# A change to a kernel

A Trainium2 kernel in Tile. Each change is traced through the code before it is run; then its result is given, and at the end why.

## The inputs

From the reference program:

~~~python
D_MODEL = 1024
BATCH = 1
SEQ = 128
DEPTH = 1
DEC_BATCH = 1
DEC_SEQ = 2048
PAST_LEN = 128
GRID_W = 64
D_MIX = D_MODEL
A_W = D_MIX // 4
B_W = D_MIX // 4
B_GROUPS = 4
B_HD = B_W // B_GROUPS
CHUNK = 128
C_W = D_MIX // 2
C_HEADS = 8
C_HD = C_W // C_HEADS
WIN_ROWS = 8
WIN_COLS = 16
Q_BLOCK = WIN_COLS
K_BLOCK = 2 * WIN_COLS
N_COL_BLOCKS = GRID_W // Q_BLOCK
CONV_K = 3
ALPHA = (2 * DEPTH) ** 0.25
BETA = (8 * DEPTH) ** -0.25
ATTN_SCALE = C_HD ** -0.5
NEG_INF = -1e30
_BRANCH_WIDTHS = (A_W, A_W, A_W, A_W, B_W, B_W, B_W, C_W, C_W, C_W, C_W)
IN_W = sum(_BRANCH_WIDTHS)
SPLIT_POINTS = tuple(sum(_BRANCH_WIDTHS[:i + 1]) for i in range(len(_BRANCH_WIDTHS) - 1))
kernel_name = "hybrid_dit_conv_gmlp_natten_step"
_first_inputs = setup_inputs
_narrow_inputs = setup_inputs
~~~

The reference program's inputs, by name, type and shape:

~~~text
x_prompt: float32 [1, 128, 1024]
x_sample: float32 [1, 2048, 1024]
cache_k: float32 [1, 1, 128, 8, 64]
cache_v: float32 [1, 1, 128, 8, 64]
c: float32 [1, 1024]
c_ctx: float32 [1024]
w_ada: float32 [1, 1024, 3072]
b_ada: float32 [1, 3072]
w_in: float32 [1, 1024, 3840]
conv_w: float32 [1, 3, 256]
gmlp_ln_g: float32 [1, 256]
gmlp_ln_b: float32 [1, 256]
w_spatial: float32 [1, 4, 128, 128]
b_spatial: float32 [1, 4, 128]
rpb: float32 [1, 8, 15, 31]
w_out: float32 [1, 1024, 1024]
ln_g: float32 [1, 1024]
ln_b: float32 [1, 1024]
~~~

## The kernel

This version passes the check below. Parts that the changes do not touch are left out, as marked.

~~~python
from contextlib import ExitStack
import numpy as np
import concourse.bass as bass
import concourse.tile as tile
import concourse.bass_isa as bass_isa
from concourse import mybir
from concourse.masks import make_identity
from concourse._compat import with_exitstack
F32 = mybir.dt.float32
F32R = mybir.dt.float32r
F16 = mybir.dt.float16
BF16 = mybir.dt.bfloat16
I32 = mybir.dt.int32
AF = mybir.ActivationFunctionType
ALU = mybir.AluOpType
AX = mybir.AxisListType
PSUM = bass.MemoryType.PSUM
DRAM = bass.MemoryType.DRAM
P = 128
D = 1024
KB = 8
LAT = 2048
CTX = 128
TOK = LAT + CTX
NT = TOK // P
HEADS = 8
ALPHA = 2.0 ** 0.25
EPS = 1e-5
TILES = [(0, 512), (512, 512), (1024, 512), (1536, 512), (2048, 128)]
# ... lines 30 to 35 stand in the diff
RSL = 767
RSP = 1008
RB_ROW0 = [0, 4, 12, 20]
RB_NROW = [11, 15, 15, 12]
COL0 = [0, 8, 24, 32]
UNITS = [(rb, j) for rb in range(4) for j in range(4)]
MASK_OFF = [0, 3 * 352, 3 * (352 + 480)]
MASK_N = 3 * (352 + 480 + 384)
def window_masks():
    import ml_dtypes
    m = np.full((P, MASK_N), -1e30, np.float32)
    for rb, rk in ((0, 0), (1, 1), (3, 2)):
        for j, jk in ((0, 0), (1, 1), (3, 2)):
            for q in range(P):
                r, c = rb * 8 + q // 16, j * 16 + q % 16
                r0 = min(max(r - 4, 0), 24)
                c0 = min(max(c - 8, 0), 48)
# ... lines 53 to 58 left out
def hybrid_step(ctx: ExitStack, tc: tile.TileContext, x_prompt, x_sample, cache_k, cache_v, c, c_ctx,
                w_ada, b_ada, w_in, conv_w, gln_g, gln_b, w_sp, b_sp, rpb, w_out, ln_g, ln_b, masks,
                y_prompt, y_sample, new_k, new_v):
    nc = tc.nc
    V, S, G, PE, SP = nc.vector, nc.scalar, nc.gpsimd, nc.tensor, nc.sync
    def open_pool(name, bufs=1, **kw):
        g = tc.tile_pool(name=name, bufs=bufs, **kw)
        return g, g.__enter__()
    def close_pool(g):
        g.__exit__(None, None, None)
    ctx.enter_context(tc.manual_schedule())
    dram = ctx.enter_context(tc.tile_pool(name="scr", bufs=1, space=DRAM))
    rp_d = dram.tile([HEADS, RP], F32, name="rp_d")
    rs_d = dram.tile([HEADS, P, RSP], F32, name="rs_d")
    v_d = dram.tile([LAT, 4, 256], F16, name="v_d")
    y_d = dram.tile([8, P, TOK], F32, name="y_d")
    g_d = dram.tile([4, D], F32, name="g_d")
    cons = ctx.enter_context(tc.tile_pool(name="cons", bufs=1, side="left"))
    wr = ctx.enter_context(tc.tile_pool(name="wr", bufs=3, side="left"))
    wst = ctx.enter_context(tc.tile_pool(name="wst", bufs=1, side="left"))
    brA = ctx.enter_context(tc.tile_pool(name="brA", bufs=1, side="left"))
    tmpA = ctx.enter_context(tc.tile_pool(name="tmpA", bufs=1, side="left"))
    yst = ctx.enter_context(tc.tile_pool(name="yst", bufs=2, side="left"))
    ident = cons.tile([P, P], F32, name="ident")
    make_identity(nc, ident)
    scal = cons.tile([P, 320], F32, name="scal")
    ncol = [0]
    def col(n=1):
        i = ncol[0]
# ... lines 88 to 95 stand in the diff
        V.tensor_scalar(out=inv, in0=b, scalar1=2.0 ** -14, scalar2=None, op0=ALU.mult)
        V.reciprocal(out=s, in_=inv)
        return s, inv
    def mul(*xs, const=None):
        o = col()
        if len(xs) == 1:
            V.tensor_scalar(out=o, in0=xs[0], scalar1=const, scalar2=None, op0=ALU.mult)
        else:
            V.tensor_scalar(out=o, in0=xs[0], scalar1=xs[1], scalar2=1.0 if const is None else const,
                            op0=ALU.mult, op1=ALU.mult)
        return o
    def all_max(x, n=1):
        o = col(n)
        G.partition_all_reduce(o, x, P, bass_isa.ReduceOp.absmax)
        return o
    def rsqrt(v, y, t):
        V.tensor_scalar(out=t.bitcast(I32), in0=v.bitcast(I32), scalar1=1, scalar2=None,
                        op0=ALU.logical_shift_right)
        V.tensor_scalar(out=y.bitcast(I32), in0=t.bitcast(I32), scalar1=-1, scalar2=0x5F3759DF,
                        op0=ALU.mult, op1=ALU.add)
        for _ in range(3):
            V.tensor_tensor(out=t, in0=y, in1=y, op=ALU.mult)
            V.scalar_tensor_tensor(out=t, in0=t, scalar=-0.5, in1=v, op0=ALU.mult, op1=ALU.mult)
            V.scalar_tensor_tensor(out=y, in0=t, scalar=1.5, in1=y, op0=ALU.add, op1=ALU.mult)
    def w_dma(pool, c0, n, tag):
# ... lines 121 to 133 stand in the diff
            G.tensor_tensor(out=w[:, 1], in0=st, in1=w[:, 0], op=ALU.subtract)
# ... lines 135 to 147 stand in the diff
    def x_load(i):
# ... lines 149 to 171 stand in the diff
    SP.dma_start(out=sc[:, :, 1], in_=c_ctx.rearrange("(k p) -> p k", p=P))
    bt = modp.tile([16, P], F32, name="bt")
    SP.dma_start(out=bt, in_=b_ada[0, 0:2 * D].rearrange("(b p) -> b p", p=P))
    S.activation(out=sct, in_=sc, func=AF.Tanh, scale=0.5)
    V.tensor_scalar(out=sct, in0=sct, scalar1=0.5, scalar2=0.5, op0=ALU.mult, op1=ALU.add)
    V.tensor_tensor(out=sc, in0=sc, in1=sct, op=ALU.mult)
    sc4 = cons.tile([P, KB, 4], F32R, name="sc4")
# ... lines 179 to 240 stand in the diff
    mm = all_max(mm, 2)
    b1, b2 = col(), col()
# ... lines 243 to 274 stand in the diff
            S.activation(out=hf[:, a], in_=tp[:, a], func=AF.Identity, scale=modT[:, 8 + k, m:m + 1],
                         bias=modT[:, k, m:m + 1])
        hv = hf[:, 0:g * n].rearrange("p (g n) -> p g n", g=g)
        hi = h_hi[:, k0:k0 + g, t0:t0 + n]
        V.tensor_copy(hi, hv)
        G.tensor_tensor(out=h_lo[:, k0:k0 + g, t0:t0 + n], in0=hv, in1=hi, op=ALU.subtract)
    side = []
    acc = [0.0]
    period = [1e9]
    def tick(ns):
        if not side:
            return
        acc[0] += ns
        while side and acc[0] >= period[0]:
            acc[0] -= period[0]
            side.pop(0)()
    def flush():
        while side:
            side.pop(0)()
    def proj(ps, w, mov, n):
        for k in range(KB):
            for i, (a, b) in enumerate(((0, h_hi), (0, h_lo), (1, h_hi))):
                PE.matmul(out=ps, lhsT=w[:, a, k, :], rhs=mov(b, k), start=(k == 0 and i == 0),
                          stop=(k == KB - 1 and i == 2))
                tick(n / 2.4)
    def nat(t0, n):
        return lambda b, k: b[:, k, t0:t0 + n]
    def tokproj(ps, w, i):
        for k in range(KB):
            for q, (a, b) in enumerate(((h_hi, 0), (h_hi, 1), (h_lo, 0))):
                PE.matmul(out=ps, lhsT=a[:, k, i * P:(i + 1) * P], rhs=w[:, b, k, :],
                          start=(k == 0 and q == 0), stop=(k == KB - 1 and q == 2))
                tick(256 / 2.4)
    def gate(ps, wd, n, pool, nm):
        th = pool.tile([P, 512], F32, name=nm, tag=nm)
        S.activation(out=th[:, :n], in_=ps, func=AF.Tanh, scale=wd["ch"])
        V.scalar_tensor_tensor(out=th[:, :n], in0=th[:, :n], scalar=1.0, in1=ps, op0=ALU.add, op1=ALU.mult)
        return th
    wV = []
    def dma_wv(p):
        wV.append(w_dma(brA, VV0 + 256 * p, 256, "z"))
    def split_wv(p):
        w_split(wV[p], xp.tile([P, 2, KB, 256], F16, name="wV", tag="wB", bufs=4), False)
        w_scale(wV[p])
    jobs = []
    for hp in range(4):
        jobs += [("q", hp, Q0 + P * hp), ("k", hp, K0 + P * hp), ("gc", hp, GC + P * hp)]
        cb = hp // 2
        if hp % 2 == 0:
            jobs += [("xa", cb, XA + P * cb), ("ca", cb, CA + P * cb)]
        else:
            jobs += [("ba", cb, BA + P * cb), ("ga", cb, GA + P * cb)]
    wj = {}
    def job_dma(n):
        if n < len(jobs):
            wj[n] = w_dma(wst, jobs[n][2], P, "wstage")
    def job_max(n):
        if n < len(jobs):
            w_max(wj[n])
    def job_split(n):
# ... lines 335 to 382 stand in the diff
            for i in range(n // P):
                for g in range(2):
                    PE.matmul(out=sps[64 * g:64 * g + 64, i * P:(i + 1) * P],
                              lhsT=vln[i][:, cb * P + 64 * g:cb * P + 64 * g + 64],
                              rhs=wspT[:, 2 * cb + g, :], start=True, stop=True)
            yb = yst.tile([P, 512], F32, name="yb", tag="yst")
            for i in range(n // P):
                V.tensor_tensor(out=yb[:, i * P:(i + 1) * P], in0=sps[:, i * P:(i + 1) * P], in1=bsb[:, cb, :], op=ALU.add)
            V.scalar_tensor_tensor(out=yb[:, :n], in0=yb[:, :n], scalar=wB["g%d" % cb]["cu"], in1=ug[:, cb, :n],
# ... lines 392 to 443 stand in the diff
            G.tensor_scalar(out=vl, in0=vl, scalar1=mv[:, i, 2:3], scalar2=mv[:, i, 3:4], op0=ALU.mult, op1=ALU.add)
# ... lines 445 to 452 stand in the diff
            proj(ups[:, :n], wug["u"][:, :, :, cb * P:cb * P + P], nat(t0, n), n)
            gps = bps.tile([P, 512], F32, name="gps", tag="pj", bufs=3)
# ... lines 455 to 493 stand in the diff
    def bound(am):
        b = col()
        V.tensor_scalar(out=b, in0=am, scalar1=b2, scalar2=1.02, op0=ALU.mult, op1=ALU.mult)
# ... lines 497 to 503 stand in the diff
        hv = v_ctx[:, 2 * p:2 * p + 2, :]
        cvs = cv_sb[:, 256 * p:256 * p + 256].rearrange("t (a b) -> t a b", a=2)
        S.activation(out=hv[:, :, 0:P], in_=cvs, func=AF.Copy, scale=s_v)
        V.scalar_tensor_tensor(out=hv[:, :, P:256], in0=cvs, scalar=s_v, in1=hv[:, :, 0:P], op0=ALU.mult, op1=ALU.subtract)
    prep_v(0)
    prep_v(1)
    for p in range(2):
        cv = wV[p]["cv"]
        for i in range(NT):
            if p == 0 and i == 1:
                spatial(*pend.pop())
            vps = bps.tile([P, 256], F32, name="vvps", tag="vps")
            tokproj(vps, wV[p]["w"], i)
            if i < NT - 1:
                vt = xp.tile([P, 2, 256], F16, name="vt", bufs=3)
            else:
                vt = v_pr[:, 2 * p:2 * p + 2, :]
            pv2 = vps.rearrange("t (a b) -> t a b", a=2)
            S.activation(out=vt[:, :, 0:P], in_=pv2, func=AF.Copy, scale=cv)
            V.scalar_tensor_tensor(out=vt[:, :, P:256], in0=pv2, scalar=cv, in1=vt[:, :, 0:P], op0=ALU.mult, op1=ALU.subtract)
            if i < NT - 1:
                SP.dma_start(out=v_d[i * P:(i + 1) * P, 2 * p:2 * p + 2, :], in_=vt)
            else:
                nv = xp.tile([P, 256], F32, name="nv", tag="hf", bufs=2)
                S.activation(out=nv, in_=vps, func=AF.Copy, scale=wV[p]["c"])
                SP.dma_start(out=new_v[0, 0, :, 4 * p:4 * p + 4, :].rearrange("t h d -> t (h d)"), in_=nv)
    flush()
    close_pool(pg)
    close_pool(xg)
    ag, ap = open_pool("attn", side="right")
    pg, aps = open_pool("aps", bufs=1, space=PSUM)
    QS = ap.tile([P, 2, TOK], F16, name="QS")
    KH = ap.tile([P, 2, TOK + CTX], F16, name="KH")
    KL = ap.tile([P, 2, TOK + CTX], F16, name="KL")
    VW = ap.tile([P, 8, 4, 256], F16, name="VW")
    sgc = ap.tile([P, TOK], F32, name="sgc")
    TB = ap.tile([P, 4, 608], F32, name="TB")
    PH = ap.tile([P, 3, 2 * 640], F16, name="PH")
    msk = ap.tile([P, MASK_N], BF16, name="msk")
    SP.dma_start(out=msk, in_=masks)
    G.memset(TB, 0.0)
    G.memset(PH, 0.0)
    z = brA.tile([P, 2180], F32, name="z", tag="z")
    G.memset(z, 0.0)
    def zr(t0, n):
        o = 1 if t0 < LAT else 2
        return z[:, t0 + o:t0 + o + n]
    def unit_view(b, k, rb):
        return b[:, k, rb * 512:(rb + 1) * 512].rearrange("p (r j c) -> p j r c", r=8, j=4)
    def qmov(t0, n):
        if t0 < LAT:
            return lambda b, k: unit_view(b, k, t0 // 512)
        return nat(t0, n)
# ... lines 557 to 569 left out
    def scale_raw(sig):
        for h in range(2):
            G.tensor_scalar(out=raws[h], in0=raws[h], scalar1=sig, scalar2=1.0, op0=ALU.mult, op1=ALU.mult)
# ... lines 573 to 575 left out
    def make_tables(u):
# ... lines 577 to 584 left out
        for h in range(2):
            G.tensor_tensor(out=TB[:, tslot(u) + h, P:P + n], in0=raws[h][:, off:off + n],
                            in1=msk[:, mo:mo + n], op=ALU.add)
    class Attn:
# ... lines 589 to 609 left out
        def scores(self, u):
# ... lines 611 to 630 left out
            for h in range(2):
# ... lines 632 to 638 left out
                else:
                    V.tensor_reduce(out=sm[:, 0:1], in_=s, op=ALU.max, axis=AX.X)
                    src = s
                V.tensor_scalar(out=sm[:, 1:2], in0=sm[:, 0:1], scalar1=st_["isig"], scalar2=-1.0, op0=ALU.mult, op1=ALU.mult)
                S.activation(out=pt[:, :P + n], in_=src, func=AF.Exp, bias=sm[:, 1:2], scale=st_["isig"], accum_out=sm[:, 2:3])
                out.append((pt, sm, n))
            self.p[u] = out
        def split(self, u):
            pr = self.p.pop(u)
# ... lines 648 to 652 left out
            for pt, sm, n in pr:
                S.activation(out=pt[:, :P + n], in_=pt[:, :P + n], func=AF.Copy, scale=sm[:, 3:4])
            ts = []
            for pt, sm, n in pr:
# ... lines 657 to 661 left out
                G.tensor_tensor(out=lo, in0=pt[:, :P + n], in1=hi, op=ALU.subtract)
                t = ap.tile([P, 10, P], F16, name="ptr", bufs=4)
                SP.dma_start_transpose(out=t[:, 0:2 * w // P, :], in_=PH[:, b, 0:2 * w])
                ts.append(t)
            self.pt[u] = (ts, w // P, n)
        def values(self, u):
            t, nch, n = self.pt.pop(u)
            hp = self.hp
            o = aps.tile([P, P], F32, name="o", tag="o")
            for ch in range(nch):
                if ch == 0:
                    vt, kk = (v_ctx if u < 16 else v_pr)[:, hp, :], P
                else:
                    rb, j = UNITS[u]
                    vt, kk = VW[:, RB_ROW0[rb] // 4 + ch - 1, j, :], min(P, n - (ch - 1) * P)
                for i, (a, b) in enumerate(((0, 0), (0, 1), (1, 0))):
                    for h in range(2):
                        PE.matmul(out=o[64 * h:64 * h + 64, :], lhsT=vt[0:kk, a * P + 64 * h:a * P + 64 * h + 64],
                                  rhs=t[h][0:kk, b * nch + ch, :], start=(ch == 0 and i == 0),
                                  stop=(ch == nch - 1 and i == 2))
# ... lines 682 to 690 left out
            else:
                ys = yst.tile([P, P], F32, name="yp", tag="yst")
                V.scalar_tensor_tensor(out=ys, in0=o, scalar=st_["cpv"], in1=sgc[:, LAT:TOK], op0=ALU.mult, op1=ALU.mult)
                SP.dma_start(out=y_d[4 + hp, :, LAT:TOK], in_=ys)
    post = {}
    def open_out():
        close_pool(ag)
        post["og"], post["op"] = open_pool("outp", side="right")
        post["wo"] = post["op"].tile([P, 2, KB, D], F32R, name="wo")
        wo_dma(0)
        wo_dma(1)
    def wo_dma(k):
        if k < KB:
            post[k] = post["op"].tile([P, D], F32, name="wos", tag="wos", bufs=2)
            SP.dma_start(out=post[k], in_=w_out[0, k * P:(k + 1) * P, :])
    def wo_split(k):
        st = post.pop(k)
        wo = post["wo"]
        S.activation(out=wo[:, 0, k, :], in_=st, func=AF.Copy)
        V.tensor_tensor(out=wo[:, 1, k, :], in0=st, in1=wo[:, 0, k, :].bitcast(F32), op=ALU.subtract)
        wo_dma(k + 2)
    later = []
    cidx = 0
    while cidx < len(jobs):
        kind, idx, _ = jobs[cidx]
        wd = wj[cidx]
        w = wd["w"]
        if kind == "q":
            if idx == 0:
                load_raw(0)
                gather_v(0)
            s_q, inv_q = pow2(bound(wd["am"]), 1.0)
# ... lines 723 to 729 stand in the diff
            wd["ch"] = mul(wd["c"], const=0.5)
        if kind == "ba":
            wa_ = wj[cidx]
            wg_ = wj[cidx + 1]
            wg_["ch"] = mul(wg_["c"], const=0.5)
            cvts = {}
            def conv(ti):
                if ti >= len(TILES):
                    return
                t0, n = TILES[ti]
                zb = t0 + (0 if t0 < LAT else 1)
                ct = tmpA.tile([P, 512], F32, name="cvt", bufs=2)
                for q in range(3):
                    o = ct if q == 0 else tmpA.tile([P, 512], F32, name="c2")
                    G.tensor_scalar(out=o[:, :n], in0=z[:, zb + q:zb + q + n], scalar1=conv_sb[:, idx, q:q + 1], scalar2=1.0,
                                    op0=ALU.mult, op1=ALU.mult)
                    if q:
                        G.tensor_tensor(out=ct[:, :n], in0=ct[:, :n], in1=o[:, :n], op=ALU.add)
                cvts[ti] = ct
            conv(0)
        for ti, (t0, n) in enumerate(TILES):
            if kind == "ba":
                p1 = aps.tile([P, 512], F32, name="p1", tag="pj", bufs=PJ)
                proj(p1[:, :n], wa_["w"], nat(t0, n), n)
                cvt = cvts.pop(ti)
                conv(ti + 1)
                V.scalar_tensor_tensor(out=cvt[:, :n], in0=p1[:, :n], scalar=wa_["c"], in1=cvt[:, :n], op0=ALU.mult, op1=ALU.mult)
                p2 = aps.tile([P, 512], F32, name="p2", tag="pj", bufs=PJ)
                proj(p2[:, :n], wg_["w"], nat(t0, n), n)
                th = gate(p2[:, :n], wg_, n, tmpA, "th")
                ya = yst.tile([P, 512], F32, name="ya", tag="yst")
                V.scalar_tensor_tensor(out=ya[:, :n], in0=th[:, :n], scalar=wg_["ch"], in1=cvt[:, :n], op0=ALU.mult, op1=ALU.mult)
                SP.dma_start(out=y_d[idx, :, t0:t0 + n], in_=ya[:, :n])
                if ti == 0:
                    job_max(cidx + 2)
                elif ti == 1:
                    job_split(cidx + 2)
                    job_dma(cidx + 3)
                elif ti == 3:
                    job_max(cidx + 3)
                continue
            ps = aps.tile([P, 512], F32, name="pj", tag="pj", bufs=PJ)
            ps = ps[:, :n]
            mov = qmov(t0, n) if kind in ("q", "gc") else nat(t0, n)
            proj(ps, w, mov, n)
            if kind == "q":
                S.activation(out=QS[0:64, 0, t0:t0 + n], in_=ps[0:64], func=AF.Copy, scale=cq[0:64])
                S.activation(out=QS[64:128, 1, t0:t0 + n], in_=ps[64:128], func=AF.Copy, scale=cq[64:128])
                V.scalar_tensor_tensor(out=QS[64:128, 0, t0:t0 + n], in0=ps[0:64], scalar=cq[0:64],
                                       in1=QS[0:64, 0, t0:t0 + n], op0=ALU.mult, op1=ALU.subtract)
                V.scalar_tensor_tensor(out=QS[0:64, 1, t0:t0 + n], in0=ps[64:128], scalar=cq[64:128],
                                       in1=QS[64:128, 1, t0:t0 + n], op0=ALU.mult, op1=ALU.subtract)
            elif kind == "k":
                for h in range(2):
                    a = slice(64 * h, 64 * h + 64)
                    S.activation(out=KH[a, h, t0:t0 + n], in_=ps[a], func=AF.Copy, scale=ckk[a])
                    V.scalar_tensor_tensor(out=KL[a, h, t0:t0 + n], in0=ps[a], scalar=ckk[a], in1=KH[a, h, t0:t0 + n],
                                           op0=ALU.mult, op1=ALU.subtract)
                rng = {1: (0, 1024), 3: (1024, 2048)}.get(ti)
                if ti == 0:
                    cps = aps.tile([P, P], F32, name="cps", tag="o")
                    PE.transpose(cps, ckt, ident)
                    for h in range(2):
                        a = slice(64 * h, 64 * h + 64)
                        S.activation(out=KH[a, h, TOK:], in_=cps[a], func=AF.Copy, scale=s_k[a])
                        V.scalar_tensor_tensor(out=KL[a, h, TOK:], in0=cps[a], scalar=s_k[a], in1=KH[a, h, TOK:],
                                               op0=ALU.mult, op1=ALU.subtract)
                if ti == 4:
                    rng = (2048, TOK + CTX)
                    kp = tmpA.tile([P, P], F32, name="kp", tag="th")
                    S.activation(out=kp, in_=ps, func=AF.Copy, scale=wd["c"])
                    def put_k(kp=kp, idx=idx):
                        kps = aps.tile([P, P], F32, name="kps", tag="o")
                        PE.transpose(kps, kp, ident)
                        kpt = tmpA.tile([P, P], F32, name="kpt", tag="c2")
                        S.activation(out=kpt, in_=kps, func=AF.Copy)
                        SP.dma_start(out=new_k[0, 0, :, 2 * idx:2 * idx + 2, :].rearrange("t h d -> t (h d)"), in_=kpt)
                    later.append(put_k)
# ... lines 808 to 858 left out
    pg, ops = open_pool("ops", bufs=3, space=PSUM)
    gam = o2.tile([P, D], F32, name="gam")
    bet = o2.tile([P, D], F32, name="bet")
    SP.dma_start(out=gam, in_=ln_g[0:1, :].broadcast_to([P, D]))
    SP.dma_start(out=bet, in_=ln_b[0:1, :].broadcast_to([P, D]))
# ... lines 864 to 866 left out
        SP.dma_start(out=g_, in_=g_d[m:m + 1, :].broadcast_to([P, D]))
        g2 = o2.tile([P, D], F32, name="g2", tag="r", bufs=3)
        SP.dma_start(out=g2, in_=g_d[2 + m:3 + m, :].broadcast_to([P, D]))
        G.tensor_tensor(out=g_, in0=g_, in1=g2, op=ALU.add)
# ... lines 871 to 876 left out
        SP.dma_start(out=yf, in_=y_d[:, :, i * P:(i + 1) * P].rearrange("f p t -> p f t"))
        xts[i] = o2.tile([P, D], F32, name="xr", bufs=3)
        SP.dma_start(out=xts[i], in_=src_rows(i))
# ... lines 880 to 885 left out
        S.activation(out=yh[:, 0], in_=yf, func=AF.Copy)
        V.tensor_tensor(out=yh[:, 1], in0=yf, in1=yh[:, 0].bitcast(F32), op=ALU.subtract)
# ... lines 888 to 891 left out
    for i in range(NT):
        out_split(i + 1)
        out_load(i + 2)
        yh, xt = yhs.pop(i), xts.pop(i)
        ps = ops.tile([P, 2, 512], F32, name="ps")
# ... lines 897 to 902 left out
        st = o2.tile([P, 2, 6], F32, name="ost", bufs=2)
# ... lines 904 to 909 left out
        mv = o2.tile([P, 6], F32, name="omv", bufs=2)
        V.bn_aggr(out=mv[:, 0:2], in_=st)
        V.tensor_scalar(out=mv[:, 1:2], in0=mv[:, 1:2], scalar1=EPS, scalar2=None, op0=ALU.add)
        rsqrt(mv[:, 1:2], mv[:, 2:3], mv[:, 3:4])
        V.tensor_scalar(out=mv[:, 4:5], in0=mv[:, 0:1], scalar1=mv[:, 2:3], scalar2=-1.0, op0=ALU.mult, op1=ALU.mult)
        S.activation(out=r, in_=r, func=AF.Identity, scale=mv[:, 2:3], bias=mv[:, 4:5])
        G.tensor_tensor(out=r, in0=r, in1=gam, op=ALU.mult)
        G.tensor_tensor(out=r, in0=r, in1=bet, op=ALU.add)
        dst = y_sample[0, i * P:(i + 1) * P, :] if i < NT - 1 else y_prompt[0]
        SP.dma_start(out=dst, in_=r)
# ... lines 920 to 926 left out
def kernel(**inputs):
# ... lines 928 to 936 left out
    for name, a in vals.items():
        arrays[f"in_{name}_dram"] = a
        args.append(nc.dram_tensor(f"in_{name}_dram", a.shape, _mybir.dt.from_np(a.dtype), kind="ExternalInput").ap())
    for i, (shape, dtype) in enumerate(_OUTS):
        dt = _mybir.dt.from_np(_np.dtype(dtype))
        args.append(nc.dram_tensor(f"out_{i}_dram", shape, dt, kind="ExternalOutput").ap())
# ... lines 943 to 946 left out
~~~

## The check

Each version is built for the chip and then run in the instruction-level simulator with its race detector on. The run must end, and the outputs must be finite and agree with the reference within bounds. A version can fail by a data race, a semaphore race, a deadlock, NaN or inf, wrong values, a read of memory that it has not written, or a refusal by the build. The simulator fills memory that was never written with NaN and refuses most reads of bytes that still belong to an earlier tile. Tile gives a tile its slot at its first write; tiles of one tag take their slots in the order in which the code first writes them, while other ready work may be reordered; a deadlock over slots is found when the kernel is built.

## Change 1, to the kernel above

~~~diff
--- before.py
+++ after.py
@@ -30,6 +30,7 @@
 XA, BA, CA, GA, U0, V0, GB = 0, 256, 512, 768, 1024, 1280, 1536
 Q0, K0, VV0, GC = 1792, 2304, 2816, 3328
 PJ = 3
+WA_BUFS = 14
 PITCH = 32
 RP = 800
 RAWN = 528
@@ -88,8 +89,8 @@
         ncol[0] += n
         assert ncol[0] <= 320
         return scal[:, i:i + n]
-    def pow2(bound, floor):
-        b, inv, s = col(), col(), col()
+    def pow2(bound, floor, n=1):
+        b, inv, s = col(n), col(n), col(n)
         V.tensor_scalar(out=b, in0=bound, scalar1=floor, scalar2=None, op0=ALU.max)
         V.tensor_scalar(out=b.bitcast(I32), in0=b.bitcast(I32), scalar1=0x7F800000, scalar2=None,
                         op0=ALU.bitwise_and)
@@ -121,13 +122,16 @@
         st = pool.tile([P, KB, n], F32, name="wstage", tag=tag)
         SP.dma_start(out=st, in_=w_in[0, :, c0:c0 + n].rearrange("(k p) f -> p k f", p=P))
         return dict(st=st)
-    def w_max(d):
-        am = col()
-        V.tensor_reduce(out=am, in_=d["st"], op=ALU.max, apply_absolute_value=True, axis=AX.XY)
-        d["am"] = all_max(am)
+    def w_max(*ds):
+        am = col(len(ds))
+        for i, d in enumerate(ds):
+            V.tensor_reduce(out=am[:, i:i + 1], in_=d["st"], op=ALU.max, apply_absolute_value=True, axis=AX.XY)
+        am = all_max(am, len(ds))
+        s, inv = pow2(am, 1e-30, len(ds))
+        for i, d in enumerate(ds):
+            d["am"], d["s"], d["inv"] = am[:, i:i + 1], s[:, i:i + 1], inv[:, i:i + 1]
     def w_split(d, w, pool_engine):
-        s, inv = pow2(d["am"], 1e-30)
-        st = d.pop("st")
+        st, s = d.pop("st"), d["s"]
         if pool_engine:
             G.tensor_scalar(out=st, in0=st, scalar1=s, scalar2=1.0, op0=ALU.mult, op1=ALU.mult)
             S.activation(out=w[:, 0], in_=st, func=AF.Copy)
@@ -135,13 +139,13 @@
         else:
             S.activation(out=w[:, 0], in_=st, func=AF.Copy, scale=s)
             V.scalar_tensor_tensor(out=w[:, 1], in0=st, scalar=s, in1=w[:, 0], op0=ALU.mult, op1=ALU.subtract)
-        d["w"], d["inv"] = w, inv
+        d["w"] = w
     def w_scale(d):
         d["c"] = mul(d["inv"], inv_h)
     conv_sb = cons.tile([P, 2, 3], F32, name="conv_sb")
     xg, xp = open_pool("xphase", side="right")
     mg, modp = open_pool("modp", side="left")
-    pg, mps = open_pool("mps", space=PSUM)
+    pg, bps = open_pool("bps", bufs=2, space=PSUM)
     def src_rows(i):
         return x_sample[0, i * P:(i + 1) * P, :] if i < NT - 1 else x_prompt[0]
     xn_t = {}
@@ -149,23 +153,17 @@
         xt = xp.tile([P, D], F32, name="xt", bufs=8)
         SP.dma_start(out=xt, in_=src_rows(i))
         xn_t[i] = xt
-    mvs = {}
-    def x_stats(i, b, nb):
-        if b == 0:
-            mvs["x"] = xp.tile([P, 4, 4], F32, name="mv", bufs=2)
-        mv = mvs["x"]
+    def x_stats(i, mv):
         st = xp.tile([P, 2, 6], F32, name="bst", bufs=2)
         for q in range(2):
             V.bn_stats(out=st[:, q, :], in_=xn_t[i][:, q * 512:(q + 1) * 512])
-        V.bn_aggr(out=mv[:, b, 0:2], in_=st)
-    def x_norm(i0, nb):
-        mv = mvs["x"][:, 0:nb]
+        V.bn_aggr(out=mv[:, 0:2], in_=st)
+    def ln_chain(mv):
         V.tensor_scalar(out=mv[:, :, 1], in0=mv[:, :, 1], scalar1=EPS, scalar2=None, op0=ALU.add)
         rsqrt(mv[:, :, 1], mv[:, :, 2], mv[:, :, 3])
         V.scalar_tensor_tensor(out=mv[:, :, 3], in0=mv[:, :, 0], scalar=-1.0, in1=mv[:, :, 2], op0=ALU.mult, op1=ALU.mult)
-        for b in range(nb):
-            x_ = xn_t[i0 + b]
-            S.activation(out=x_, in_=x_, func=AF.Identity, scale=mv[:, b, 2:3], bias=mv[:, b, 3:4])
+    def x_norm(i, mv):
+        S.activation(out=xn_t[i], in_=xn_t[i], func=AF.Identity, scale=mv[:, 2:3], bias=mv[:, 3:4])
     sc = modp.tile([P, KB, 2], F32, name="sc")
     sct = modp.tile([P, KB, 2], F32, name="sct")
     SP.dma_start(out=sc[:, :, 0], in_=c[0].rearrange("(k p) -> p k", p=P))
@@ -179,62 +177,74 @@
     S.activation(out=sc4[:, :, 0:2], in_=sc, func=AF.Copy)
     V.tensor_tensor(out=sc4[:, :, 2:4], in0=sc, in1=sc4[:, :, 0:2].bitcast(F32), op=ALU.subtract)
     wB = {}
-    modT_ps = mps.tile([P, 16, 4], F32, name="modT_ps")
-    bT_ps = mps.tile([P, 16], F32, name="bT_ps")
-    PE.transpose(bT_ps, bt, ident[0:16, 0:16])
-    bT = modp.tile([P, 16, 1], F32, name="bT")
-    V.tensor_copy(bT[:, :, 0], bT_ps)
-    V.tensor_scalar(out=bT[:, 8:16, :], in0=bT[:, 8:16, :], scalar1=1.0, scalar2=None, op0=ALU.add)
+    UG = {"u0": U0, "g0": GB, "u1": U0 + P, "g1": GB + P}
+    was = {}
+    def ada_dma(part, k):
+        was[part, k] = modp.tile([P, D], F32, name="wa", bufs=WA_BUFS)
+        SP.dma_start(out=was[part, k], in_=w_ada[0, k * P:(k + 1) * P, part * D:(part + 1) * D])
+    for k in range(KB):
+        ada_dma(0, k)
+        if k == 0:
+            x_load(NT - 1)
+    wB["v"] = w_dma(brA, V0, 256, "z")
+    x_load(0)
+    for k in range(KB):
+        ada_dma(1, k)
+    for nm in ("u0", "g0"):
+        wB[nm] = w_dma(wr, UG[nm], P, "wring")
+    x_load(1)
+    wB["u1"] = w_dma(wr, UG["u1"], P, "wring")
+    wB["g1"] = w_dma(wst, UG["g1"], P, "wstage")
+    wsp = xp.tile([P, 4, P], F32, name="wsp", tag="hf", bufs=2)
+    SP.dma_start(out=wsp, in_=w_sp[0].rearrange("g p q -> p g q"))
+    gln = xp.tile([P, 256], F32, name="gln")
+    bln = xp.tile([P, 256], F32, name="bln")
+    SP.dma_start(out=gln, in_=gln_g[0:1, :].broadcast_to([P, 256]))
+    SP.dma_start(out=bln, in_=gln_b[0:1, :].broadcast_to([P, 256]))
+    bsb = xp.tile([P, 2, P], F32, name="bsb")
+    for g in range(4):
+        SP.dma_start(out=bsb[64 * (g % 2):64 * (g % 2) + 64, g // 2, :],
+                     in_=b_sp[0, g:g + 1, :].broadcast_to([64, P]))
+    for i in range(2, 7):
+        x_load(i)
+    modT_ps = bps.tile([P, 3, 16], F32, name="modT_ps", tag="vps")
+    PE.transpose(modT_ps[:, 2, :], bt, ident[0:16, 0:16])
+    bT = modp.tile([P, 16], F32, name="bT")
+    V.tensor_copy(bT, modT_ps[:, 2, :])
+    V.tensor_scalar(out=bT[:, 8:16], in0=bT[:, 8:16], scalar1=1.0, scalar2=None, op0=ALU.add)
     modT = cons.tile([P, 16, 2], F32, name="modT")
-    m4T = modp.tile([P, 16, 4], F32, name="m4T")
-    def ada_block(part, k, pool, eng, bufs, tag, htag, hbufs):
-        wa = pool.tile([P, D], F32, name="wa", tag=tag, bufs=bufs)
-        SP.dma_start(out=wa, in_=w_ada[0, k * P:(k + 1) * P, part * D:(part + 1) * D])
-        wh = pool.tile([P, D], F32R, name="wah", tag=htag, bufs=hbufs)
-        wl = pool.tile([P, D], F32R, name="wal", tag=htag, bufs=hbufs)
-        S.activation(out=wh, in_=wa, func=AF.Copy)
-        eng.tensor_tensor(out=wl, in0=wa, in1=wh.bitcast(F32), op=ALU.subtract)
-        return wh, wl
-    def ada_mm(ps, ws, k):
-        for g in range(2):
-            for q in range(2):
-                PE.matmul(out=ps[:, g, :], lhsT=sc4[:, k, :], rhs=ws[q][:, g * 512:(g + 1) * 512],
-                          start=(k == 0 and q == 0), stop=(k == KB - 1 and q == 1))
-    x_load(NT - 1)
-    UG = {"u0": U0, "g0": GB, "u1": U0 + P, "g1": GB + P}
+    mvp = modp.tile([P, 2, 4], F32, name="mvp")
+    tp16 = []
     for part in range(2):
-        m4ps = mps.tile([4, 2, 512], F32, name="m4ps", bufs=2)
+        ps = [bps.tile([P, 512], F32, name="m4ps", tag=t, bufs=b) for t, b in ((("pj", 3), ("pj", 3)), (("pj", 3), ("sps", 1)))[part]]
         for k in range(KB):
-            ws = ada_block(part, k, modp, V if k % 2 else G, 4, "wa", "wah", 8)
-            ada_mm(m4ps, ws, k)
-            if part == 0 and k == 2:
-                x_stats(NT - 1, 0, 1)
-                x_norm(NT - 1, 1)
-            if part == 1:
-                if k == 0:
-                    wB["v"] = w_dma(brA, V0, 256, "z")
-                elif k == 3:
-                    w_max(wB["v"])
-                elif k == 5:
-                    w_split(wB["v"], xp.tile([P, 2, KB, 256], F16, name="wB", bufs=4), False)
-                elif k == 6:
-                    x_load(0)
-                    x_load(1)
-                elif k == 7:
-                    for nm in ("u0", "g0", "u1"):
-                        wB[nm] = w_dma(wr, UG[nm], P, "wring")
-                    wB["g1"] = w_dma(wst, UG["g1"], P, "wstage")
-                    x_load(2)
-                    x_load(3)
-        m4 = modp.tile([4, 2, 512], F32, name="m4", bufs=2)
-        S.activation(out=m4[:, 0], in_=m4ps[:, 0], func=AF.Copy)
-        V.tensor_copy(m4[:, 1], m4ps[:, 1])
+            for g in range(2):
+                PE.matmul(out=ps[g][0:2, :], lhsT=sc[:, k, :], rhs=was[part, k][:, g * 512:(g + 1) * 512],
+                          start=(k == 0), stop=(k == KB - 1))
+            if (part, k) == (0, 2):
+                x_stats(NT - 1, mvp[:, 0])
+                ln_chain(mvp[:, 0:1])
+                x_norm(NT - 1, mvp[:, 0])
+            if (part, k) == (1, 0):
+                w_max(wB["v"])
+                w_split(wB["v"], xp.tile([P, 2, KB, 256], F16, name="wB", bufs=4), False)
+            if (part, k) == (1, 4):
+                x_stats(0, mvp[:, 1])
+                ln_chain(mvp[:, 1:2])
+                x_norm(0, mvp[:, 1])
+                for h in range(2):
+                    tp = bps.tile([P, 512], F32, name="tp", tag="tp")
+                    for j in range(4):
+                        PE.transpose(tp[:, j * P:(j + 1) * P], xn_t[NT - 1][:, (4 * h + j) * P:(4 * h + j + 1) * P], ident)
+                    tp16.append(tp)
+        m4 = modp.tile([2, 2, 512], F32, name="m4", bufs=2)
+        S.activation(out=m4[:, 0], in_=ps[0][0:2, :], func=AF.Copy)
+        V.tensor_copy(m4[:, 1], ps[1][0:2, :])
+        mT = modT_ps[:, part, :].rearrange("p (b m) -> p b m", m=2)
         for b in range(8):
-            PE.transpose(modT_ps[:, 8 * part + b, :], m4[:, b // 4, (b % 4) * P:(b % 4) * P + P], ident[0:4, 0:4])
+            PE.transpose(mT[:, b, :], m4[:, b // 4, (b % 4) * P:(b % 4) * P + P], ident[0:2, 0:2])
         sl = slice(8 * part, 8 * part + 8)
-        V.tensor_copy(m4T[:, sl], modT_ps[:, sl])
-        V.tensor_tensor(out=modT[:, sl], in0=m4T[:, sl, 0:2], in1=m4T[:, sl, 2:4], op=ALU.add)
-        V.tensor_tensor(out=modT[:, sl], in0=modT[:, sl], in1=bT[:, sl].to_broadcast([P, 8, 2]), op=ALU.add)
+        V.tensor_tensor(out=modT[:, sl], in0=mT, in1=bT[:, sl].rearrange("p (b o) -> p b o", o=1).to_broadcast([P, 8, 2]), op=ALU.add)
     mm = col(2)
     V.tensor_reduce(out=mm[:, 0:1], in_=modT[:, 0:8, :], op=ALU.max, apply_absolute_value=True, axis=AX.XY)
     V.tensor_reduce(out=mm[:, 1:2], in_=modT[:, 8:16, :], op=ALU.max, apply_absolute_value=True, axis=AX.XY)
@@ -243,32 +253,21 @@
     V.scalar_tensor_tensor(out=b1, in0=mm[:, 1:2], scalar=32.0, in1=mm[:, 0:1], op0=ALU.mult, op1=ALU.add)
     s_h, inv_h = pow2(b1, 1e-20)
     V.tensor_scalar(out=modT, in0=modT, scalar1=s_h, scalar2=None, op0=ALU.mult)
-    V.tensor_tensor(out=b2, in0=mm[:, 1:2], in1=mm[:, 0:1], op=ALU.add)
-    V.tensor_scalar(out=b2, in0=b2, scalar1=1024.0, scalar2=None, op0=ALU.mult)
-    close_pool(pg)
     close_pool(mg)
     hg, hp_ = open_pool("hp", side="left")
     h_hi = hp_.tile([P, KB, TOK], F16, name="h_hi")
     h_lo = hp_.tile([P, KB, TOK], F16, name="h_lo")
-    gln = xp.tile([P, 256], F32, name="gln")
-    bln = xp.tile([P, 256], F32, name="bln")
-    SP.dma_start(out=gln, in_=gln_g[0:1, :].broadcast_to([P, 256]))
-    SP.dma_start(out=bln, in_=gln_b[0:1, :].broadcast_to([P, 256]))
-    bsb = xp.tile([P, 2, P], F32, name="bsb")
-    for g in range(4):
-        SP.dma_start(out=bsb[64 * (g % 2):64 * (g % 2) + 64, g // 2, :],
-                     in_=b_sp[0, g:g + 1, :].broadcast_to([64, P]))
-    wsp = xp.tile([P, 4, P], F32, name="wsp", tag="hf", bufs=2)
-    SP.dma_start(out=wsp, in_=w_sp[0].rearrange("g p q -> p g q"))
-    wspT = xp.tile([P, 4, P], F32, name="wspT")
-    pg, bps = open_pool("bps", bufs=2, space=PSUM)
-    def make_h(t0, n, k0, g):
-        m = 0 if t0 < LAT else 1
+    def transposed(t0, n, k0, g):
         tp = bps.tile([P, 512], F32, name="tp", tag="tp")
         for k in range(k0, k0 + g):
             for i in range(n // P):
                 o = (k - k0) * n + i * P
                 PE.transpose(tp[:, o:o + P], xn_t[t0 // P + i][:, k * P:(k + 1) * P], ident)
+        return tp
+    def make_h(t0, n, k0, g, tp=None):
+        m = 0 if t0 < LAT else 1
+        if tp is None:
+            tp = transposed(t0, n, k0, g)
         hf = xp.tile([P, 512], F32, name="hf", bufs=2)
         for k in range(k0, k0 + g):
             a = slice((k - k0) * n, (k - k0 + 1) * n)
@@ -335,48 +334,49 @@
         if n < len(jobs):
             w_split(wj[n], wr.tile([P, 2, KB, P], F16, name="wring"), True)
             w_scale(wj[n])
-    SP.dma_start(out=conv_sb[:, 0, :], in_=conv_w[0, :, 0:P].rearrange("t p -> p t"))
-    SP.dma_start(out=conv_sb[:, 1, :], in_=conv_w[0, :, P:2 * P].rearrange("t p -> p t"))
-    rp_sb = xp.tile([HEADS, RP], F32, name="rp_sb", tag="ug", bufs=2)
-    G.memset(rp_sb, 0.0)
-    SP.dma_start(out=rp_sb[:, 144:144 + 480].rearrange("h (r c) -> h r c", c=PITCH)[:, :, 0:31], in_=rpb[0])
-    SP.dma_start(out=rp_d, in_=rp_sb)
     def skew_bias(h):
         SP.dma_start(out=bass.AP(tensor=rs_d.tensor, offset=rs_d.offset + h * P * RSP,
                                  ap=[[16 * RSP + 32, 8], [RSP + 1, 16], [1, RSL]]),
                      in_=bass.AP(tensor=rp_d.tensor, offset=rp_d.offset + h * RP, ap=[[0, 8], [0, 16], [1, RSL]]))
-    wst_ps = bps.tile([P, 4, P], F32, name="wst_ps", tag="tp")
-    for g in range(4):
-        PE.transpose(wst_ps[:, g, :], wsp[:, g, :], ident)
-    S.activation(out=wspT, in_=wst_ps, func=AF.Copy)
+    for j in range(2):
+        make_h(LAT, P, 4 * j, 4, tp16[j])
+    w_scale(wB["v"])
+    V.tensor_tensor(out=b2, in0=mm[:, 1:2], in1=mm[:, 0:1], op=ALU.add)
+    V.tensor_scalar(out=b2, in0=b2, scalar1=1024.0, scalar2=None, op0=ALU.mult)
+    BT = [(LAT, 128), (0, 128), (128, 128), (256, 256), (512, 512), (1024, 512), (1536, 512)]
+    wug = {"u": xp.tile([P, 2, KB, 256], F16, name="wB", bufs=4), "g": xp.tile([P, 2, KB, 256], F16, name="wB", bufs=4)}
+    def prep_ug(cb):
+        u, g = wB["u%d" % cb], wB["g%d" % cb]
+        w_max(u, g)
+        w_split(u, wug["u"][:, :, :, cb * P:cb * P + P], False)
+        w_split(g, wug["g"][:, :, :, cb * P:cb * P + P], False)
+        w_scale(u)
+        w_scale(g)
+        g["ch"] = mul(g["c"], const=0.5)
+        g["cu"] = mul(g["ch"], u["c"])
+    wspT = xp.tile([P, 4, P], F32, name="wspT")
     cv_sb = xp.tile([P, 512], F32, name="cv_sb")
-    SP.dma_start(out=cv_sb, in_=cache_v[0, 0].rearrange("t h d -> t (h d)"))
-    ck_sb = xp.tile([P, 512], F32, name="ck_sb", tag="hf", bufs=2)
-    SP.dma_start(out=ck_sb, in_=cache_k[0, 0].rearrange("t h d -> t (h d)"))
     ckm = col(2)
-    V.tensor_reduce(out=ckm[:, 0:1], in_=ck_sb, op=ALU.max, apply_absolute_value=True, axis=AX.X)
-    V.tensor_reduce(out=ckm[:, 1:2], in_=cv_sb, op=ALU.max, apply_absolute_value=True, axis=AX.X)
-    ckm = all_max(ckm, 2)
-    BT = [(LAT, 128), (0, 128), (128, 128), (256, 256), (512, 512), (1024, 512), (1536, 512)]
-    for k in range(0, KB, 4):
-        make_h(LAT, P, k, 4)
-    w_scale(wB["v"])
-    wug = {"u": xp.tile([P, 2, KB, 256], F16, name="wB", bufs=4), "g": xp.tile([P, 2, KB, 256], F16, name="wB", bufs=4)}
-    def prep_ug(nm):
-        w_max(wB[nm])
-        cb = int(nm[1])
-        w_split(wB[nm], wug[nm[0]][:, :, :, cb * P:cb * P + P], False)
-        w_scale(wB[nm])
-        if nm[0] == "g":
-            wB[nm]["ch"] = mul(wB[nm]["c"], const=0.5)
-            wB[nm]["cu"] = mul(wB[nm]["ch"], wB["u%d" % cb]["c"])
-    prep_ug("u0")
-    prep_ug("g0")
-    x_stats(0, 0, 2)
-    x_stats(1, 1, 2)
-    x_norm(0, 2)
-    prep_ug("u1")
-    prep_ug("g1")
+    def prep_consts():
+        wst_ps = bps.tile([P, 4, P], F32, name="wst_ps", tag="tp")
+        for g in range(4):
+            PE.transpose(wst_ps[:, g, :], wsp[:, g, :], ident)
+        S.activation(out=wspT, in_=wst_ps, func=AF.Copy)
+    def load_cache():
+        SP.dma_start(out=conv_sb[:, 0, :], in_=conv_w[0, :, 0:P].rearrange("t p -> p t"))
+        SP.dma_start(out=conv_sb[:, 1, :], in_=conv_w[0, :, P:2 * P].rearrange("t p -> p t"))
+        SP.dma_start(out=cv_sb, in_=cache_v[0, 0].rearrange("t h d -> t (h d)"))
+        ck_sb = tmpA.tile([P, 512], F32, name="ck_sb", tag="cvt", bufs=2)
+        SP.dma_start(out=ck_sb, in_=cache_k[0, 0].rearrange("t h d -> t (h d)"))
+        rp_sb = xp.tile([HEADS, RP], F32, name="rp_sb", tag="ug", bufs=2)
+        G.memset(rp_sb, 0.0)
+        SP.dma_start(out=rp_sb[:, 144:144 + 480].rearrange("h (r c) -> h r c", c=PITCH)[:, :, 0:31], in_=rpb[0])
+        SP.dma_start(out=rp_d, in_=rp_sb)
+        return ck_sb
+    def cache_max(ck_sb):
+        V.tensor_reduce(out=ckm[:, 0:1], in_=ck_sb, op=ALU.max, apply_absolute_value=True, axis=AX.X)
+        V.tensor_reduce(out=ckm[:, 1:2], in_=cv_sb, op=ALU.max, apply_absolute_value=True, axis=AX.X)
+    prep_ug(0)
     def spatial(t0, n, vln, ug):
         for cb in range(2):
             sps = bps.tile([P, 512], F32, name="sps", tag="sps", bufs=1)
@@ -392,52 +392,52 @@
                                    op0=ALU.mult, op1=ALU.mult)
             SP.dma_start(out=y_d[2 + cb, :, t0:t0 + n], in_=yb[:, :n])
     pend = []
+    nxt = {1: mvp[:, 1:2]}
     for ti, (t0, n) in enumerate(BT):
+        nb = n // P
+        xs = [(BT[ti + 2][0] + i * P) // P for i in range(BT[ti + 2][1] // P)] if ti + 2 < len(BT) else []
+        for i in {1: range(7, 8), 3: range(8, 12), 4: range(12, 16)}.get(ti, ()):
+            x_load(i)
+        if ti == 2:
+            ck_sb = load_cache()
+        if ti == 3:
+            side.append(lambda: cache_max(ck_sb))
+            dma_wv(0)
+        if ti == 4:
+            side.append(lambda: w_max(wV[0]))
+            side.append(lambda: split_wv(0))
+            side.append(lambda: dma_wv(1))
+        if ti == 5:
+            job_dma(0)
+            side.append(lambda: w_max(wV[1]))
         if ti + 1 < len(BT):
             n0, nn = BT[ti + 1]
-            i0, nb = n0 // P, nn // P
-            if ti == 1:
-                for i in range(2):
-                    x_stats(2 + i, i, 2)
-                x_norm(2, 2)
-            if ti == 3:
-                dma_wv(0)
-            if ti == 4:
-                side.append(lambda: w_max(wV[0]))
-                side.append(lambda: split_wv(0))
-                side.append(lambda: dma_wv(1))
-            if ti == 5:
-                job_dma(0)
-            for i in {0: range(4, 8), 3: range(8, 12), 4: range(12, 16)}.get(ti, ()):
-                x_load(i)
-            if ti > 1:
-                for i in range(nb):
-                    side.append(lambda i=i, i0=i0, nb=nb: x_stats(i0 + i, i, nb))
-                side.append(lambda i0=i0, nb=nb: x_norm(i0, nb))
             gk = 512 // nn
             for k in range(0, KB, gk):
                 side.append(lambda k=k, n0=n0, nn=nn, gk=gk: make_h(n0, nn, k, gk))
-            acc[0] = 0.0
-            period[0] = (24 * (n // P) * 107 + 96 * n / 2.4) / (len(side) + 1.0)
-        else:
-            side.append(lambda: w_max(wV[1]))
-            side.append(lambda: split_wv(1))
-            acc[0] = 0.0
-            period[0] = 11000.0
-        nb = n // P
-        mv = xp.tile([P, 4, 4], F32, name="mv2", bufs=2)
+        mv = xp.tile([P, 8, 4], F32, name="mv", bufs=2)
+        for j, i in enumerate(xs):
+            side.append(lambda i=i, mv=mv, j=nb + j: x_norm(i, mv[:, j]))
+        if ti + 1 < len(BT):
+            est = 24 * nb * 107 + 96 * n / 2.4
+            period[0] = max(700.0, (est - 3500.0) / len(side))
+            acc[0] = 0.5 * period[0]
         vraw = xp.tile([P, 4, 256], F32, name="vraw", bufs=2)
-        for i in range(nb):
-            vps = bps.tile([P, 256], F32, name="vps", tag="vps")
-            tokproj(vps, wB["v"]["w"], t0 // P + i)
-            S.activation(out=vraw[:, i], in_=vps, func=AF.Copy, scale=wB["v"]["c"])
-            st = xp.tile([P, 6], F32, name="bst2", bufs=2)
-            V.bn_stats(out=st, in_=vraw[:, i])
-            V.bn_aggr(out=mv[:, i, 0:2], in_=st)
-        mb = mv[:, 0:nb]
-        V.tensor_scalar(out=mb[:, :, 1], in0=mb[:, :, 1], scalar1=EPS, scalar2=None, op0=ALU.add)
-        rsqrt(mb[:, :, 1], mb[:, :, 2], mb[:, :, 3])
-        V.scalar_tensor_tensor(out=mb[:, :, 3], in0=mb[:, :, 0], scalar=-1.0, in1=mb[:, :, 2], op0=ALU.mult, op1=ALU.mult)
+        for i in range(max(nb, len(xs))):
+            if i < nb:
+                vps = bps.tile([P, 256], F32, name="vps", tag="vps")
+                tokproj(vps, wB["v"]["w"], t0 // P + i)
+                S.activation(out=vraw[:, i], in_=vps, func=AF.Copy, scale=wB["v"]["c"])
+                if ti == 0:
+                    prep_ug(1)
+                    prep_consts()
+            if i < len(xs):
+                x_stats(xs[i], mv[:, nb + i])
+            if i < nb:
+                st = xp.tile([P, 6], F32, name="bst2", bufs=2)
+                V.bn_stats(out=st, in_=vraw[:, i])
+                V.bn_aggr(out=mv[:, i, 0:2], in_=st)
+        ln_chain(mv[:, 0:nb + len(xs)])
         vln = []
         for i in range(nb):
             vl = vraw[:, i]
@@ -445,8 +445,8 @@
             G.tensor_tensor(out=vl, in0=vl, in1=gln, op=ALU.mult)
             G.tensor_tensor(out=vl, in0=vl, in1=bln, op=ALU.add)
             vln.append(vl)
-        if pend:
-            spatial(*pend.pop())
+        if ti == 6:
+            side.append(lambda: split_wv(1))
         ug = xp.tile([P, 2, 512], F32, name="ug", bufs=2)
         for cb in range(2):
             ups = bps.tile([P, 512], F32, name="ups", tag="pj", bufs=3)
@@ -455,39 +455,53 @@
             proj(gps[:, :n], wug["g"][:, :, :, cb * P:cb * P + P], nat(t0, n), n)
             th = gate(gps[:, :n], wB["g%d" % cb], n, tmpA, "th")
             V.tensor_tensor(out=ug[:, cb, :n], in0=ups[:, :n], in1=th[:, :n], op=ALU.mult)
+            if cb == 0 and pend:
+                spatial(*pend.pop())
         pend.append((t0, n, vln, ug))
         flush()
-    gps4 = [bps.tile([4, 1, 512], F32, name="gp%d" % g, tag="tp") for g in range(2)]
+    gps4 = [bps.tile([4, 512], F32, name="gp%d" % g, tag="tp") for g in range(2)]
     gws = {}
+    def gate_dma(k):
+        if k < KB:
+            gws[k] = xp.tile([P, D], F32, name="wa", tag="xt", bufs=8)
+            SP.dma_start(out=gws[k], in_=w_ada[0, k * P:(k + 1) * P, 2 * D:3 * D])
     def gate_block(k):
-        if k < KB:
-            gws[k] = ada_block(2, k, xp, V, 8, "xt", "xt", 8)
         if k > 0:
             ws = gws.pop(k - 1)
             for g in range(2):
                 for q in range(2):
-                    PE.matmul(out=gps4[g][:, 0, :], lhsT=sc4[:, k - 1, :], rhs=ws[q][:, g * 512:(g + 1) * 512],
+                    PE.matmul(out=gps4[g], lhsT=sc4[:, k - 1, :], rhs=ws[q][:, g * 512:(g + 1) * 512],
                               start=(k == 1 and q == 0), stop=(k == KB and q == 1))
+        if k < KB:
+            wh = xp.tile([P, D], F32R, name="wah", tag="xt", bufs=8)
+            wl = xp.tile([P, D], F32R, name="wal", tag="xt", bufs=8)
+            S.activation(out=wh, in_=gws[k], func=AF.Copy)
+            V.tensor_tensor(out=wl, in0=gws[k], in1=wh.bitcast(F32), op=ALU.subtract)
+            gws[k] = wh, wl
+        gate_dma(k + 2)
     def gate_end():
         gba = xp.tile([4, D], F32, name="gba", tag="xt", bufs=8)
         G.memset(gba, 0.0)
         SP.dma_start(out=gba[0:2], in_=b_ada[0:1, 2 * D:3 * D].broadcast_to([2, D]))
         for g in range(2):
-            V.tensor_tensor(out=gba[:, g * 512:(g + 1) * 512], in0=gps4[g][:, 0, :], in1=gba[:, g * 512:(g + 1) * 512], op=ALU.add)
+            V.tensor_tensor(out=gba[:, g * 512:(g + 1) * 512], in0=gps4[g], in1=gba[:, g * 512:(g + 1) * 512], op=ALU.add)
         SP.dma_start(out=g_d, in_=gba)
+    gate_dma(0)
+    gate_dma(1)
     for k in range(KB + 1):
         side.append(lambda k=k: gate_block(k))
     side.append(gate_end)
-    for h in range(HEADS):
-        side.append(lambda h=h: skew_bias(h))
     side.append(lambda: job_max(0))
     side.append(lambda: job_split(0))
     side.append(lambda: job_dma(1))
+    for h in range(HEADS):
+        side.append(lambda h=h: skew_bias(h))
     side.append(lambda: job_max(1))
     side.append(lambda: job_split(1))
     side.append(lambda: job_dma(2))
     acc[0] = 0.0
     period[0] = 3000.0
+    cam = all_max(ckm, 2)
     v_ctx = cons.tile([P, 4, 256], F16, name="v_ctx")
     v_pr = cons.tile([P, 4, 256], F16, name="v_pr")
     inv_v = []
@@ -497,7 +511,7 @@
         return b
     def prep_v(p):
         b = bound(wV[p]["am"])
-        V.tensor_tensor(out=b, in0=b, in1=ckm[:, 1:2], op=ALU.max)
+        V.tensor_tensor(out=b, in0=b, in1=cam[:, 1:2], op=ALU.max)
         s_v, iv = pow2(b, 1.0)
         inv_v.append(iv)
         wV[p]["cv"] = mul(wV[p]["c"], s_v)
@@ -723,7 +737,7 @@
             cq = mul(wd["c"], s_q)
         elif kind == "k":
             b = bound(wd["am"])
-            V.tensor_tensor(out=b, in0=b, in1=ckm[:, 0:1], op=ALU.max)
+            V.tensor_tensor(out=b, in0=b, in1=cam[:, 0:1], op=ALU.max)
             s_k, inv_k = pow2(b, 1.0)
             ckk = mul(wd["c"], s_k)
         elif kind == "gc":
~~~

### Trace

**Step 1. The diff, in order.**
- `WA_BUFS = 14`; `pow2` takes a width n.
- `w_max(*ds)` does one all-reduce and one `pow2` for several weights; `w_split` reads `d["s"]`.
- The `mps` pool goes; `bps` opens before the modulation phase.
- LayerNorm helpers split into `x_stats`, `ln_chain`, `x_norm`.
- All 16 `w_ada` loads are queued first; fp32 matmuls replace the split F32R ones; PSUM tags `vps`, `pj`, `sps`, `tp` are borrowed.
- `wsp` (tag `hf`), `gln`, `bln`, `bsb` load earlier; `rp_sb` (tag `ug`) and `ck_sb` (tag `cvt`) load at ti=2.
- The BT loop queues `x_norm` on `side`; `spatial` moves after cb=0.
- The gate phase prefetches; `cam` replaces the reduced `ckm`.

**Step 2. pow2 and w_max.** For two weights `am` is [P,2], and `all_max(am, len(ds))` writes a fresh [P,2]. `s[:, i:i+1]` is a [P,1] scalar. Columns per weight are 1+1+3, as before, so the 320 limit is not pressed. Does every `w_split` follow a `w_max`? v at (1,0), `prep_ug`, `w_max(wV[p])` before `split_wv(p)`, and `job_max` before `job_split`: yes.

**Step 3. PSUM.** vps 2 + pj 3 + sps 1 + tp 2 = 8 banks. `modT_ps` takes one vps. Part 0 takes two pj; part 1 takes the third pj and sps. The two g groups sit in different banks, so neither `start` clears the other's bits. `tp16` holds both tp slots until `make_h(LAT, ..., tp16[j])`; no other tp allocation lies between.

**Step 4. The new matmul.** lhsT `sc[:, k, :]` is F32 [128,2], rhs is F32 [128,512], out `ps[g][0:2, :]` is one bank. Both operands are fp32 in SBUF, N=512 is legal, and precision does not fall. The transposes take [2,128] with `ident[0:2, 0:2]` into [128,2]. The add reads one PSUM operand and `bT` viewed as [P,8,1] broadcast. `bT` is written before part 0. `sc4` survives in `cons` for the gate.

**Step 5. Space.** modp: wa 14×4096 = 57344, m4 2×4096 = 8192, bt 512, plus a few small tiles: about 66.5 KB. It closes before hp opens, which needs 2×34816 = 69632 on the same side. The peak is then hp's, and that phase barely grows: mv [P,8,4] replaces two [P,4,4] tags, and ck_sb uses the existing cvt slots. It fits.

**Step 6. Sixteen wa tiles in fourteen slots.** `ada_dma(1, 6)` needs the slot of wa(0,0), whose last readers are the k=0 matmuls written later. Is there a cycle? SP stalls there. The PE work up to those matmuls needs `bt`, `sc`, `ident` and wa(0,0), all loaded by earlier SP entries. The matmuls finish, (1,6) goes, and (1,7) follows (0,1). Nothing behind the stall (u0, g0, xt1, wsp) is needed by (0,0) or (0,1). xt16 and wB["v"] precede it. No cycle of data or queue order exists. It does depend on the scheduler letting PE run ahead of a stalled SP under `manual_schedule()`, which per-engine order allows.

**Step 7. Tag hf.** `wsp` holds one of two slots until `prep_consts`, which comes after the first tokproj. `make_h(LAT)` j=0 and j=1 and side calls each need an hf meanwhile. Each hf is released after its h_lo subtraction, so all can use the other slot. Strict rotation would hand j=1 the wsp slot and deadlock, but slots come from a free pool, so it closes.

**Step 8. Tag ug.** ug0 and ug1 take both slots; ug0 is freed by `spatial` in ti=1. At ti=2 `rp_sb` takes that slot and frees it after its DMA to `rp_d`. ug2 is written at cb=0 while ug1 waits for `spatial`, so ug2 needs rp_sb's slot. That DMA depends only on the memset and rpb load. Again the free pool closes it. Later trips hold two ug at most. vraw likewise holds two.

**Step 9. Can x_norm pop before ln_chain?** Its statistics are written in the tokproj loop, where each i adds 2560 ns of ticks.
- ti=0: period 4188/3 = 1396; (698+2560)/1396 = 2.3, so two pops, both make_h.
- ti=1: 1047; 3083/1047 = 2.94, two pops against two make_h. Close, but safe.
- ti=2: max(700, 523) = 700; 2910/700 = 4.16, four pops against four make_h.
- ti=3: 913.5; 5577/913.5 = 6.1 against nine entries ahead.
- ti=4: 1816.8; 11148/1816.8 = 6.1 against eleven.
- ti=5 and ti=6 have none.

Every x_norm comes after `ln_chain`; `flush()` ends each trip, so make_h of the next trip sees normalised data. mv indices reach nb+4 = 8 at ti=4, within 8.

**Step 10. xt ring.** Tiles 16 and 0..6 fill eight slots. Tile 7 (ti=1) takes 16's, freed by the tp16 transposes. Tiles 8..11 (ti=3) follow 0..3, whose make_h ran by ti=2. Tiles 12..15 (ti=4) follow 4..7 from ti=3. x_stats(7) at ti=2 has its load. Gate tiles need about six at once.

**Step 11. wB and z.** The tag wB holds v, u, g and wV0. wV1 needs v's slot, and `split_wv(1)` is queued only after the last tokproj on v at ti=6. `dma_wv(1)` comes after split_wv(0) frees z. g1's wstage slot is freed by `prep_ug(1)` at ti=0, ahead of `job_dma(0)` at ti=5.

**Step 12. Moved reads.** `cache_max` runs in ti=3's side after `load_cache` at ti=2; `cam` is formed before `prep_v` and the k branch. `rp_d` is written at ti=2 and read by skew_bias in the later side list. wspT is written at ti=0 and first read by spatial at ti=1. b2 is written before bound. `nxt` slices `mvp` after modp closes, but emits no instruction.

**Step 13. Weighing.** No certain fault stands. The riskiest access is `ada_dma(1, 6)` ahead of the code that frees its slot; `PE.matmul(... rhs=was[part, k] ...)` at (0,0), which needs nothing behind the stall, closes it. The hf and ug tags rest on free-pool slots. If anything failed, a slot deadlock would be first. The forecast is a pass.

Verdict before the run: it passes the check (chance of passing: 73 in 100).

### Result

The version passed the check.

## Why change 1 passed

A near version deadlocked:

~~~text
DeadlockException: Deadlock detected!
Tile wV_1748 (needed by I-1749, InstActivation from kernel.py::140) is waiting for a slot of tag 'wB' of pool 'xphase' (bufs=4); all of that tag's slots are held by wB_244, wB_333, wB_334, wV_1361.
Tile vps_1803 (needed by I-1804, InstMatmult from kernel.py::304) is waiting for a slot of tag 'vps' (without tag= or offset=, a tile's tag is its name) of pool 'bps' (bufs=2); all of that tag's slots are held by vps_1732, vps_1765.
If the tiles on a line above must be live at the same time, raise bufs= for their tag or give some of them another tag.
  line 956, in kernel: with _tile.TileContext(nc) as tc:
~~~

From that version to this one:

~~~diff
--- before.py
+++ after.py
@@ -411,5 +411,4 @@
             job_dma(0)
             side.append(lambda: w_max(wV[1]))
-            side.append(lambda: split_wv(1))
         if ti + 1 < len(BT):
             n0, nn = BT[ti + 1]
@@ -447,4 +446,6 @@
             G.tensor_tensor(out=vl, in0=vl, in1=bln, op=ALU.add)
             vln.append(vl)
+        if ti == 6:
+            side.append(lambda: split_wv(1))
         ug = xp.tile([P, 2, 512], F32, name="ug", bufs=2)
         for cb in range(2):
~~~

The easiest place to break is tag `wB` with `bufs=4`: v, u, g and the first `wV` fill it, and u and g are read until the end of the loop. The second `wV` must therefore take v's slot, free only after the last `tokproj(vps, wB["v"]["w"], ...)` at ti=6. Here `if ti == 6: side.append(lambda: split_wv(1))` stands below that loop, so every v read is written before `w_split`'s activation.

The near version queued the split at ti=5. With 10 entries its period was 27252/10 = 2725 ns, starting half full, so the second pop came at about 4088 ns, in the i=1 `tokproj`, after 15 of its 24 matmuls. That fits `vps_1732` followed by `wV_1748`. I-1749 then waited on ACT for a `wB` slot held by `wB_244`, likely v. Under `manual_schedule()` ACT keeps the written order, so the evacuations of `vps_1732` and `vps_1765`, written later, stood behind it. I-1804 found no `vps` slot, PE stopped, and the remaining v reads never ran. The message supplies the holders; the code supplies the order.

The trace in hindsight. The forecast was right. Step 11 decided it: it gave the four `wB` holders, v's slot for the second `wV`, and the append after the last v `tokproj`. It did not spell out the ACT and `vps` loop that an earlier append makes.

Recounted, one clause is false and changes nothing: step 6 counts `ident` among the things loaded by earlier SP entries, but `make_identity(nc, ident)` builds it on the chip, ahead of the stall all the same. Step 9's pops hold: 2.3, 2.9, 4.2, 6.1 and 6.1, against 2, 2, 4, 9 and 11 entries ahead of the first `x_norm`. Step 13 named `ada_dma(1, 6)` the riskiest access; that is a ranking, and the near run shows `wB` was the tighter place.

Step 6 rested on PE running ahead of a stalled SP, and steps 7 and 8 on slots from a free pool rather than strict rotation. The pass settles that none of the three deadlocks in this build.

To carry over. When a split or other tile write is moved into a queue of side jobs popped between matmuls, count the tag's holders and check that the last read of the tile whose slot it needs is written before the earliest possible pop. If not, look for evacuations behind it on the same in-order engine that those reads need.
